# A change to a kernel

A Trainium2 kernel in Tile for eight cores. Each change is traced through the code before it is run; then its result is given, and at the end why.

## The inputs

From the reference program:

~~~python
D_MODEL = 1024
BATCH = 1
SEQ = 512
DEPTH = 2
N_MIXERS = 2
EXPAND = 2
D_INNER = EXPAND * D_MODEL
M_HEADS = 4
M_HEAD_DIM = D_INNER // M_HEADS
CONV_WIDTH = 4
G_HEADS = 4
G_KEY_DIM = D_INNER // 2
G_KEY_HEAD = G_KEY_DIM // G_HEADS
G_VAL_HEAD = D_INNER // G_HEADS
G_GATE_RANK = 16
G_GATE_TAU = 16.0
G_IN_WIDTH = 2 * G_KEY_DIM + 2 * D_INNER + G_GATE_RANK
CHUNK = 64
NORM_EPS = 1e-6
N_MLSTM_LAYERS = (DEPTH + 1) // 2
N_GLA_LAYERS = DEPTH // 2
kernel_name = 'hybrid_mlstm_gla_sandwich'
_drawn_inputs = setup_float32
def setup_float32(seed: int = 0) -> dict:
    key = jax.random.key(0)
    ks = jax.random.split(key, 24)
    nA, nB, E, D = N_MLSTM_LAYERS, N_GLA_LAYERS, D_INNER, D_MODEL
    def nrm(k, shape, scale=1.0):
        return jax.random.normal(k, shape, jnp.float32) * scale
    f_bias = jnp.linspace(3.0, 6.0, M_HEADS, dtype=jnp.float32)[None, :] + nrm(ks[10], (nA, M_HEADS), 0.1)
    i_bias = nrm(ks[11], (nA, M_HEADS), 0.1)
    return {
        'x': nrm(ks[0], (BATCH, SEQ, D)),
        'pre_norm_w': 1.0 + nrm(ks[1], (DEPTH, D), 0.02),
        'post_norm_w': 1.0 + nrm(ks[2], (DEPTH, D), 0.02),
        'm_w_in': nrm(ks[3], (nA, D, 2 * E), D ** -0.5),
        'm_conv_w': nrm(ks[4], (nA, CONV_WIDTH, E), CONV_WIDTH ** -0.5),
        'm_conv_b': nrm(ks[5], (nA, E), 0.02),
        'm_wq': nrm(ks[6], (nA, M_HEADS, M_HEAD_DIM, M_HEAD_DIM), M_HEAD_DIM ** -0.5),
        'm_wk': nrm(ks[7], (nA, M_HEADS, M_HEAD_DIM, M_HEAD_DIM), M_HEAD_DIM ** -0.5),
        'm_wv': nrm(ks[8], (nA, M_HEADS, M_HEAD_DIM, M_HEAD_DIM), M_HEAD_DIM ** -0.5),
        'm_w_gate': nrm(ks[9], (nA, 3 * E, 2 * M_HEADS), 0.1 * (3 * E) ** -0.5),
        'm_b_gate': jnp.concatenate([i_bias, f_bias], axis=-1),
        'm_norm_w': 1.0 + nrm(ks[12], (nA, E), 0.02),
        'm_skip': 1.0 + nrm(ks[13], (nA, E), 0.02),
        'm_w_out': nrm(ks[14], (nA, E, D), E ** -0.5),
        'g_w_in': nrm(ks[15], (nB, D, G_IN_WIDTH), D ** -0.5),
        'g_w_gate_up': nrm(ks[16], (nB, G_GATE_RANK, G_KEY_DIM), G_GATE_RANK ** -0.5),
        'g_b_gate': nrm(ks[17], (nB, G_KEY_DIM), 0.1),
        'g_norm_w': 1.0 + nrm(ks[18], (nB, E), 0.02),
        'g_w_out': nrm(ks[19], (nB, E, D), E ** -0.5),
    }
def setup_float32(seed=0):
    import zlib
    import numpy as np
    out = dict(_drawn_inputs(seed))
    spreads = {}
    factors = {}
    for name, (base, spread) in spreads.items():
        noise = np.random.default_rng([zlib.crc32(name.encode()), seed]).standard_normal(out[name].shape)
        drawn = base * np.exp(spread * noise) if base else spread * noise
        out[name] = __import__('jax').numpy.asarray(drawn.astype(out[name].dtype))
    for name, factor in factors.items():
        out[name] = (out[name] * factor).astype(out[name].dtype)
    return out
def setup_inputs():
    return {k: jnp.asarray(v).astype(jnp.bfloat16) for k, v in setup_float32(0).items()}
~~~

## The kernel

This version passes the check below.

~~~python
import math
import concourse.bass as bass
from concourse import mybir
from concourse.replica_groups import get_cc_xor_peer_info
ACT = mybir.ActivationFunctionType
ALU = mybir.AluOpType
AX = mybir.AxisListType
ET = mybir.EngineType
BF = mybir.dt.bfloat16
F32 = mybir.dt.float32
HEAD = ("core_a", "core_b")
ALL = ("core_a", "core_b", "hbm")
GROUPS = [list(range(8))]
EPS = 1e-6
T16 = 1.0 / 16
LNEXP = "natural_log_exp_and_others"
def input_shard_spec():
    return {
        "m_conv_w": (None, None, ALL),
        "m_conv_b": (None, ALL),
        "m_wq": (None, HEAD, None, None),
        "m_wk": (None, HEAD, None, None),
        "m_wv": (None, HEAD, None, None),
        "m_norm_w": (None, ALL),
        "m_skip": (None, ALL),
        "g_w_gate_up": (None, None, ALL),
        "g_b_gate": (None, ALL),
        "g_norm_w": (None, ALL),
    }
def kernel(tc, ins, outs):
    nc = tc.nc
    out = outs[0]
    ds = bass.ds
    with (
        tc.sbuf_pool(name="sb", bufs=1) as sb,
        tc.sbuf_pool(name="wk", bufs=2) as wk,
        tc.psum_pool(name="pa", bufs=6) as pa,
        tc.psum_pool(name="pm", bufs=1) as pm,
        tc.psum_pool(name="pw", bufs=1) as pwp,
        tc.manual_schedule(engines={ET.PE, ET.Activation, ET.DVE, ET.SP}),
    ):
        body(nc, tc, ins, out, ds, sb, wk, pa, pm, pwp)
def body(nc, tc, ins, out, ds, sb, wk, pa, pm, pwp):
    V, S, P, G = nc.vector, nc.scalar, nc.tensor, nc.gpsimd
    def big(shape=(128, 512), dt=F32):
        return pa.tile(list(shape), dt, name="a", tag="a")
    def after(inst, *earlier):
        for e in earlier:
            tc.add_manual_dep(inst.ins, e.ins.name, mybir.DependencyInfo(mybir.DependencyClass.Sync, mybir.DependencyReason.DATA), reason="dma order")
        return inst
    def kp(ap):
        return ap.rearrange("(k p) e -> p k e", p=128)
    def to_peer(cc, *sends):
        for arm in tc.SwitchCoreId([ET.Pool], n=128):
            pi = get_cc_xor_peer_info(arm.logical, 1)
            for dst, src, sem in sends:
                cc.remote_dma(dst, src, remote_sem=sem, pid=pi.peer_pid, routing_id=pi.peer_routing_id, dma_engine_mask=pi.peer_dma_mask)
        for dst, _, sem in sends:
            cc.wait_inc(sem, bin(pi.peer_dma_mask).count("1"), acquire=[dst])
    zz = sb.tile([128, 512], BF, name="zz")
    V.memset(zz[:], 0.0)
    idf = sb.tile([128, 128], F32, name="idf")
    G.memset(idf[:], 0.0)
    G.affine_select(out=idf[:], in_=idf[:], pattern=[[-1, 128]], compare_op=ALU.not_equal, fill=1.0, base=0, channel_multiplier=1)
    idb = sb.tile([128, 128], BF, name="idb")
    V.tensor_copy(out=idb[:], in_=idf[:])
    epst = sb.tile([128, 1], F32, name="epst")
    V.memset(epst[:], EPS)
    onf = sb.tile([128, 128], F32, name="onf")
    V.memset(onf[:], 1.0)
    onb = sb.tile([128, 128], BF, name="onb")
    V.memset(onb[:], 1.0)
    pk = sb.tile([128, 4, 516], BF, name="pk")
    pk2 = sb.tile([128, 4, 516], BF, name="pk2")
    V.memset(pk[:, :, 0:4], 0.0)
    xt = sb.tile([128, 4, 1024], BF, name="xt", tag="T_xt")
    v0 = sb.tile([8, 128], BF, name="v0")
    def load_x(n):
        return nc.sync.dma_start(out=xt[:, n, :], in_=ins["x"][0, n * 128:(n + 1) * 128, :])
    load_x(0)
    nc.sync.dma_start(out=v0[:], in_=ins["pre_norm_w"][0].rearrange("(r c) -> r c", c=128))
    lastx = load_x(1)
    v1 = sb.tile([5, 256], BF, name="v1")
    nc.sync.dma_start(out=v1[0:4, :], in_=ins["m_conv_w"][0])
    nc.sync.dma_start(out=v1[4:5, :], in_=ins["m_conv_b"][:, :])
    gpid = nc.gpsimd.partition_id()
    pid = nc.sync.partition_id()
    def offs(p):
        r = p % 2
        return p * 256, (p // 2) * 512 + (256 - r * 256), r * 256, 256 - r * 256
    own, _, lo, lx = offs(pid)
    gown, goth, glo, _ = offs(gpid)
    wu = sb.tile([128, 8, 256], BF, name="wu", tag="T_wu")
    win = kp(ins["m_w_in"][0])
    for h in range(2):
        nc.sync.dma_start(out=wu[:, 4 * h:4 * h + 4, :], in_=win[:, 4 * h:4 * h + 4, ds(own, 256)])
        load_x(2 + h)
    wg = sb.tile([128, 3, 4, 8], BF, name="wg")
    gw = ins["m_w_gate"][0].rearrange("(i h) g -> i h g", i=3)
    for o, c in ((gown, 0), (goth, 2)):
        for i in range(3):
            after(G.dma_start(out=wg[:, i, c:c + 2, :], in_=gw[i, ds(o, 256), :].rearrange("(k p) g -> p k g", p=128)), lastx)
    bgr = sb.tile([128, 8], BF, name="bgr")
    G.dma_start(out=bgr[:], in_=ins["m_b_gate"][0].partition_broadcast(128))
    v2 = sb.tile([16, 128], BF, name="v2")
    r = 0
    for src, rows in (
        (ins["m_norm_w"][0], 2), (ins["m_skip"][0], 2), (ins["g_norm_w"][0], 2), (ins["pre_norm_w"][1], 8),
    ):
        G.dma_start(out=v2[r:r + rows, :], in_=src.rearrange("(r c) -> r c", c=128))
        r += rows
    wq = sb.tile([128, 4, 256], BF, name="wq", tag="T_wq")
    wkk = sb.tile([128, 4, 256], BF, name="wkk", tag="T_wkk")
    wv = sb.tile([128, 4, 256], BF, name="wv")
    wqo = sb.tile([128, 2, 256], BF, name="wqo", tag="T_wqo")
    wko = sb.tile([128, 2, 256], BF, name="wko", tag="T_wko")
    wvo = sb.tile([128, 2, 256], BF, name="wvo", tag="T_wvo")
    for t, o, nm in ((wq, wqo, "m_wq"), (wkk, wko, "m_wk"), (wv, wvo, "m_wv")):
        a = kp(ins[nm][0, 0, ds(lo, 256), :])
        nc.sync.dma_start(out=t[:, 0:2, :], in_=a[:, :, ds(lo, 256)])
        nc.sync.dma_start(out=o[:], in_=a[:, :, ds(lx, 256)])
    wz = sb.tile([128, 8, 256], BF, name="wz", tag="T_wz")
    for t, nm in ((wq, "m_wq"), (wkk, "m_wk"), (wv, "m_wv")):
        nc.sync.dma_start(out=t[:, 2:4, :], in_=kp(ins[nm][0, 0, ds(lx, 256), :])[:, :, ds(lo, 256)])
    nc.sync.dma_start(out=wz[:], in_=win[:, :, ds(own + 2048, 256)])
    wo = sb.tile([128, 16, 1024], BF, name="wo")
    wod, wo_n = [], [0]
    def load_wo(n):
        for _ in range(n):
            c = wo_n[0]
            wo_n[0] += 1
            wod.append(after(
                nc.sync.dma_start(out=wo[:, c:c + 1, :], in_=kp(ins["m_w_out"][0, 128 * c:128 * (c + 1), :])),
                *wod[-2:-1]))
    xo = sb.tile([128, 512], BF, name="xo")
    pw = sb.tile([128, 2, 512], BF, name="pw")
    for h in range(2):
        nc.sync.dma_start(out=pw[h * 64:(h + 1) * 64, :, :], in_=ins["post_norm_w"][:, h * 512:(h + 1) * 512].partition_broadcast(64))
        nc.sync.dma_start(out=xo[h * 64:(h + 1) * 64, :], in_=ins["x"][0, ds(pid * 64, 64), h * 512:(h + 1) * 512])
    load_wo(4)
    o512 = sb.tile([128, 128], BF, name="o512")
    G.memset(o512[:], 1.0 / 512)
    tri = sb.tile([128, 128], F32, name="tri")
    G.affine_select(out=tri[:], in_=onf[:], pattern=[[1, 128]], compare_op=ALU.is_ge, fill=0.0, base=0, channel_multiplier=-1)
    zr = sb.tile([128, 512], F32, name="zr", tag="T_zr")
    G.memset(zr[:], 0.0)
    mbig = sb.tile([128, 128], F32, name="mbig")
    G.tensor_scalar(out=mbig[:], in0=tri[:], scalar1=-1e30, scalar2=1e30, op0=ALU.mult, op1=ALU.add)
    bg = sb.tile([128, 4, 2, 2], F32, name="bg")
    for u in range(2):
        G.tensor_scalar(out=bg[:, :, u, :], in0=bgr[:].rearrange("p (g h) -> p h g", g=2), scalar1=0.125, scalar2=None, op0=ALU.mult)
    comb = sb.tile([128, 128], F32, name="comb")
    G.memset(comb[:], 0.0)
    for b in (0, 64, -64):
        G.affine_select(out=comb[:], in_=comb[:], pattern=[[-1, 128]], compare_op=ALU.not_equal, fill=1.0 / 1024, base=b, channel_multiplier=1)
    trm = sb.tile([128, 128], F32, name="trm")
    G.tensor_scalar(out=trm[:], in0=tri[:], scalar1=-1.0, scalar2=None, op0=ALU.add)
    tri16 = sb.tile([128, 128], F32, name="tri16")
    G.tensor_scalar(out=tri16[:], in0=tri[:], scalar1=T16, scalar2=None, op0=ALU.mult)
    mcum = sb.tile([128, 128], BF, name="mcum")
    G.tensor_copy(out=mcum[:], in_=tri[:])
    mend = sb.tile([128, 128], BF, name="mend")
    G.tensor_scalar(out=mend[:], in0=tri[:], scalar1=-1.0, scalar2=1.0, op0=ALU.mult, op1=ALU.add)
    mmid = sb.tile([128, 128], BF, name="mmid")
    m64 = sb.tile([128, 128], BF, name="m64")
    for h in range(2):
        c = slice(64 * h, 64 * h + 64)
        G.tensor_tensor(out=mmid[:, c], in0=tri[:, c], in1=tri[:, 64 * h + 31:64 * h + 32].to_broadcast([128, 64]), op=ALU.subtract)
    t63 = tri[:, 63:64].to_broadcast([128, 64])
    G.tensor_tensor(out=m64[:, 0:64], in0=t63, in1=tri[:, 0:64], op=ALU.subtract)
    G.tensor_tensor(out=m64[:, 64:128], in0=tri[:, 64:128], in1=t63, op=ALU.subtract)
    o16 = sb.tile([128, 1], F32, name="o16")
    G.memset(o16[:], 0.0)
    G.affine_select(out=o16[:], in_=o16[:], pattern=[[-1, 1]], compare_op=ALU.not_equal, fill=1.0, base=-16, channel_multiplier=1)
    gr = sb.tile([128, 8, 32], BF, name="gr")
    G.memset(gr[:], 0.0)
    gup = sb.tile([128, 128], BF, name="gup")
    G.memset(gup[:], 0.0)
    apart = sb.tile([128, 1280], BF, name="apart")
    G.memset(apart[64:128, 0:512], 0.0)
    def warm(n, rhs=None):
        p = pwp.tile([128, 512], F32, name="w", tag="w")
        for _ in range(n):
            P.matmul(p[:], lhsT=zz[:, 0:128], rhs=zz[:] if rhs is None else rhs, start=True, stop=True)
    def rms_scale(ssq_ap, name, scale, n=1):
        l = wk.tile([128, n], F32, name="l" + name, tag="rl")
        S.activation(l[:], ssq_ap, ACT.Ln, bias=epst[:], scale=scale)
        e = wk.tile([128, n], F32, name="e" + name, tag="re")
        S.activation(e[:], l[:], ACT.Exp, scale=-0.5)
        return e
    S.preload_act_table_set(LNEXP)
    pre0 = sb.tile([128, 8], F32, name="pre0")
    cv = sb.tile([128, 2, 5], F32, name="cv")
    dg = sb.tile([128, 8, 128], BF, name="dg")
    ss = sb.tile([128, 4], F32, name="ss")
    hT = sb.tile([128, 8, 512], BF, name="hT", tag="T_hT")
    sqa = sb.tile([128, 1024], BF, name="sqa")
    sqb = sb.tile([128, 1024], BF, name="sqb")
    px = [[big((128, 4, 256), BF) for _ in range(2)] for _ in range(2)]
    pu = [big(), big()]
    def square(n):
        if n % 2 == 0:
            V.tensor_tensor_reduce(out=sqa[:], in0=xt[:, n, :], in1=xt[:, n, :], scale=1.0, scalar=0.0, op0=ALU.mult, op1=ALU.add, accum_out=ss[:, n:n + 1])
        else:
            S.activation(sqb[:], xt[:, n, :], ACT.Square, accum_out=ss[:, n:n + 1])
    def x_trans(n):
        for k in range(8):
            P.transpose(px[n // 2][k // 4][:, k % 4, (n % 2) * 128:(n % 2) * 128 + 128], xt[:, n, k * 128:(k + 1) * 128], idb[:])
    def x_evict(t, *ks):
        for k in ks:
            o, i_ = hT[:, k, 256 * t:256 * t + 256], px[t][k // 4][:, k % 4, :]
            if k < 4:
                V.tensor_scalar(out=o, in0=i_, scalar1=pre0[:, k:k + 1], scalar2=None, op0=ALU.mult)
            else:
                S.activation(o, i_, ACT.Copy, scale=pre0[:, k:k + 1])
    def u_own(t, *ks):
        for k in ks:
            for b in range(2):
                P.matmul(pu[b][:, 256 * t:256 * t + 256], lhsT=wu[:, k, b * 128:(b + 1) * 128], rhs=hT[:, k, 256 * t:256 * t + 256], start=(k == 0), stop=(k == 7))
    warm(6)
    square(0)
    x_trans(0)
    warm(1)
    pv0 = pm.tile([128, 8], BF, name="pv0", tag="m")
    P.transpose(pv0[:], v0[:], idb[0:8, 0:8])
    V.tensor_copy(out=pre0[:], in_=pv0[:])
    square(1)
    x_trans(1)
    x_evict(0, 0, 1, 2, 3, 4, 5, 6, 7)
    warm(1)
    pv1 = pm.tile([128, 2, 8], BF, name="pv1", tag="m")
    for b in range(2):
        P.transpose(pv1[:, b, 0:5], v1[:, b * 128:(b + 1) * 128], idb[0:5, 0:5])
    V.tensor_copy(out=cv[:], in_=pv1[:, :, 0:5])
    square(2)
    u_own(0, 0, 1, 2, 3)
    for b in range(2):
        for j in range(4):
            if b == 0:
                V.tensor_scalar(out=dg[:, j, :], in0=idb[:], scalar1=cv[:, b, j:j + 1], scalar2=None, op0=ALU.mult)
            else:
                S.activation(dg[:, 4 + j, :], idb[:], ACT.Copy, scale=cv[:, b, j:j + 1])
    x_trans(2)
    u_own(0, 4, 5, 6, 7)
    warm(1)
    square(3)
    x_trans(3)
    l = wk.tile([128, 4], F32, name="lx", tag="rl")
    S.activation(l[:], ss[:], ACT.Ln, bias=epst[:], scale=1.0 / 1024)
    rs = sb.tile([128, 4], BF, name="rs")
    S.activation(rs[:], l[:], ACT.Exp, scale=-0.5)
    x_evict(1, 0, 1, 2, 3, 4, 5, 6, 7)
    warm(1)
    idv = idf[:].unsqueeze(1).to_broadcast([128, 4, 128])
    dr = sb.tile([128, 4, 128], BF, name="dr")
    V.tensor_tensor(out=dr[:], in0=idb[:].unsqueeze(1).to_broadcast([128, 4, 128]), in1=rs[:].unsqueeze(2).to_broadcast([128, 4, 128]), op=ALU.mult)
    u_own(1, 0, 1, 2, 3, 4)
    prb = big()
    P.matmul(prb[:], lhsT=onb[:], rhs=dr[:].rearrange("p a b -> p (a b)"), start=True, stop=True)
    u_own(1, 5, 6, 7)
    rb = sb.tile([128, 512], F32, name="rb", tag="T_rb")
    S.activation(rb[:], prb[:], ACT.Copy)
    S.preload_act_table_set("silu_and_others")
    def proj(w, col, n_k, rhs):
        p = big()
        for k in range(n_k):
            P.matmul(p[:], lhsT=w[:, k, col:col + 128], rhs=rhs(k), start=(k == 0), stop=(k == n_k - 1))
        return p
    def hk0(k):
        return hT[:, k, :]
    def wtrans(nm, w, o):
        p = big((128, 4, 256), BF)
        for e in range(4):
            for d in range(2):
                P.transpose(p[:, e, d * 128:(d + 1) * 128], w[:, d, e * 128:(e + 1) * 128] if e < 2 else o[:, d, (e - 2) * 128:(e - 1) * 128], idb[:])
        return sb.tile([128, 4, 256], BF, name="wT" + nm, tag="T_wT" + nm), p
    wT = [wtrans("q", wq, wqo), wtrans("k", wkk, wko), wtrans("v", wv, wvo)]
    for b in range(2):
        V.tensor_tensor(out=pk[:, b, 4:516], in0=pu[b][:], in1=rb[:], op=ALU.mult)
    for t, p in wT:
        V.tensor_copy(out=t[:], in_=p[:])
    for b in range(2):
        pc = big()
        for j in range(4):
            P.matmul(pc[:], lhsT=dg[:, b * 4 + j, :], rhs=pk[:, b, 1 + j:513 + j], start=(j == 0), stop=(j == 3))
        S.activation(pk[:, 2 + b, 4:516], pc[:], ACT.Silu, bias=cv[:, b, 4:5])
    S.preload_act_table_set(LNEXP)
    qk = sb.tile([128, 4, 512], BF, name="qk", tag="T_qk")
    qk2 = sb.tile([128, 4, 512], BF, name="qk2", tag="T_qk2")
    glr = sb.tile([128, 8, 8], F32, name="glr")
    rec = sb.tile([128, 3, 8, 64], BF, name="rec", tag="T_rec")
    bcr = sb.tile([128, 2, 2, 8, 64], BF, name="bcr", tag="T_bcr")
    cm = tc.collective(replica_groups=GROUPS, shared_outs=[pk2[:], glr[:], qk2[:], rec[:], bcr[:]], sems=7)
    cc = cm.__enter__()
    sm = cc.sems
    to_peer(cc, *[(pk2[:, 2 * h:2 * h + 2], pk[:, 2 * h:2 * h + 2], sm[h]) for h in range(2)])
    def uT(d, a, n):
        return (pk if d < 2 else pk2)[:, d % 2, 4 + a:4 + a + n]
    def uck(d):
        return (pk if d < 2 else pk2)[:, 2 + d % 2, 4:516]
    pqk = [big() for _ in range(4)]
    def qk_mm(i, *d_s):
        w = wq if i < 2 else wkk
        for d in d_s:
            P.matmul(pqk[i][:], lhsT=w[:, d, (i % 2) * 128:(i % 2) * 128 + 128], rhs=uck(d), start=(d == 0), stop=(d == 3))
    pg = pm.tile([128, 2, 2, 8], F32, name="pg", tag="m")
    for d in range(2):
        for i in range(2):
            for e in range(4):
                P.matmul(pg[:, 0, d, :], lhsT=wT[i][0][:, e, d * 128:(d + 1) * 128], rhs=wg[:, i, e, :], start=(i + e == 0), stop=(i == 1 and e == 3))
        for e in range(4):
            P.matmul(pg[:, 1, d, :], lhsT=wT[2][0][:, e, d * 128:(d + 1) * 128], rhs=wg[:, 2, e, :], start=(e == 0), stop=(e == 3))
    wgd = sb.tile([128, 4, 4, 2, 2], BF, name="wgd")
    for u in range(2):
        V.tensor_copy(out=wgd[:, :, :, u, :], in_=pg[:].rearrange("p a d (g h) -> p (a d) h g", g=2))
    for i in range(4):
        qk_mm(i, 0)
    pgt = pm.tile([128, 4, 16], F32, name="pgt", tag="m")
    for t in range(4):
        for i in range(4):
            s = (0, 1, 2, 3)[i]
            P.matmul(pgt[:, t, :], lhsT=pk[:, s, 4 + t * 128:4 + (t + 1) * 128], rhs=wgd[:, (s + 2) % 4].rearrange("p a b c -> p (a b c)"), start=(i == 0), stop=(i == 3))
    gl = sb.tile([128, 8, 4, 2], F32, name="gl")
    V.tensor_tensor(
        out=gl[:], in0=pgt[:].rearrange("p t (s g) -> p s t g", g=2),
        in1=bg[:].rearrange("p h u g -> p (h u) g").unsqueeze(2).to_broadcast([128, 8, 4, 2]), op=ALU.add)
    inc = cc.remote_dma_broadcast_einops(glr[:], gl[:].rearrange("p s t g -> p (s t g)"), remote_sem=sm[2], rearrange="R p (S f) -> S p R f", sizes={"f": 8})
    cc.wait_inc(sm[2], inc, acquire=[glr[:]])
    for i in range(4):
        qk_mm(i, 1)
    pv2 = pm.tile([128, 16], BF, name="pv2", tag="m")
    P.transpose(pv2[:, 0:14], v2[0:14, :], idb[0:14, 0:14])
    vec = sb.tile([128, 14], F32, name="vec")
    V.tensor_copy(out=vec[:], in_=pv2[:, 0:14])
    mns, gnw, pre1 = sb.tile([128, 4], F32, name="mns"), vec[:, 4:6], vec[:, 6:14]
    V.tensor_scalar(out=mns[:], in0=vec[:, 0:4], scalar1=0.5, scalar2=None, op0=ALU.mult)
    ucs = sb.tile([128, 2, 512], BF, name="ucs", tag="T_ucs")
    for b in range(2):
        G.tensor_scalar(out=ucs[:, b, :], in0=pk[:, 2 + b, 4:516], scalar1=mns[:, 2 + b:3 + b], scalar2=None, op0=ALU.mult)
    gs = sb.tile([128, 4, 2], F32, name="gs")
    for i in (0, 2, 1, 3):
        qk_mm(i, 2, 3)
        if i < 2:
            S.activation(qk[:, i, :], pqk[i][:], ACT.Copy)
        else:
            V.tensor_copy(out=qk[:, i, :], in_=pqk[i][:])
        if i == 2:
            V.tensor_reduce(out=gs[:].rearrange("p a b -> p (a b)"), in_=glr[:].rearrange("p r f -> p f r"), axis=AX.X, op=ALU.add)
            ga = sb.tile([128, 4], F32, name="ga")
            V.scalar_tensor_tensor(out=ga[:], in0=gs[:, :, 1], scalar=-1.0, in1=gs[:, :, 1], op0=ALU.mult, op1=ALU.max)
    S.activation(ga[:], ga[:], ACT.Exp, scale=-1.0)
    S.activation(ga[:], ga[:], ACT.Ln, bias=1.0)
    lf = sb.tile([128, 4], F32, name="lf")
    V.scalar_tensor_tensor(out=lf[:], in0=gs[:, :, 1], scalar=0.0, in1=ga[:], op0=ALU.min, op1=ALU.subtract)
    to_peer(cc, (qk2[:], qk[:], sm[3]))
    wod.append(cc.last_trigger)
    load_wo(12)
    S.preload_act_table_set("exp_and_others")
    vs = sb.tile([128, 4, 256], BF, name="vs", tag="T_vs")
    pvs = [big((128, 2, 256)) for _ in range(2)]
    def v_blk0(*bs):
        for s in bs:
            for d in range(4):
                P.matmul(pvs[s // 2][:, s % 2, :], lhsT=uT(d, s * 128, 128), rhs=wv[:, d, :], start=(d == 0), stop=(d == 3))
    v_blk0(0, 1)
    S.activation(vs[:, 0:2, :], pvs[0][:], ACT.Copy)
    lfs = sb.tile([128, 4], F32, name="lfs")
    V.tensor_tensor_scan(out=lfs[:], data0=lf[:], data1=zr[:, 0:4], initial=0.0, op0=ALU.add, op1=ALU.add)
    pF = pm.tile([128, 4], F32, name="pF", tag="m")
    P.matmul(pF[:], lhsT=trm[:], rhs=lf[:], start=True, stop=False)
    P.matmul(pF[:], lhsT=onf[:], rhs=lfs[:], start=False, stop=True)
    fs = sb.tile([128, 4], F32, name="fs")
    aa = sb.tile([128, 4], F32, name="aa")
    V.tensor_sub(out=aa[:], in0=gs[:, :, 0], in1=pF[:])
    V.tensor_copy(out=fs[:], in_=pF[:])
    df = sb.tile([128, 4, 128], F32, name="df", tag="T_df")
    G.tensor_tensor(out=df[:], in0=idv, in1=fs[:].unsqueeze(2).to_broadcast([128, 4, 128]), op=ALU.mult)
    da = sb.tile([128, 4, 128], BF, name="da", tag="T_da")
    pA = big()
    ms = sb.tile([128, 4, 128], F32, name="ms", tag="T_ms")
    msf = ms[:].rearrange("p a b -> p (a b)")
    md = sb.tile([128, 4, 128], F32, name="md", tag="T_md")
    v_blk0(2)
    for h in range(2):
        b = slice(2 * h, 2 * h + 2)
        V.tensor_tensor(out=da[:, b], in0=idb[:].unsqueeze(1).to_broadcast([128, 2, 128]), in1=aa[:, b].unsqueeze(2).to_broadcast([128, 2, 128]), op=ALU.mult)
        P.matmul(pA[:, 256 * h:256 * h + 256], lhsT=onb[:], rhs=da[:, b].rearrange("p a b -> p (a b)"), start=True, stop=True)
    aw = sb.tile([128, 4], F32, name="aw")
    V.tensor_scalar(out=aw[:], in0=aa[:], scalar1=-0.5 * math.log(512.0), scalar2=None, op0=ALU.add)
    v_blk0(3)
    S.activation(vs[:, 2:4, :], pvs[1][:], ACT.Copy)
    V.tensor_tensor_scan(out=msf[:, 0:256], data0=pA[:, 0:256], data1=zr[:, 0:256], initial=0.0, op0=ALU.max, op1=ALU.max)
    V.tensor_tensor_scan(out=msf[:, 256:512], data0=pA[:, 256:512], data1=zr[:, 0:256], initial=msf[:, 255:256], op0=ALU.max, op1=ALU.max)
    for h in range(2):
        b = slice(2 * h, 2 * h + 2)
        V.tensor_tensor(out=md[:, b], in0=ms[:, b], in1=mbig[:].unsqueeze(1).to_broadcast([128, 2, 128]), op=ALU.add)
    ws = []
    for j in range(4):
        n = 512 - 128 * j
        w = sb.tile([128, n], F32, name=f"w{j}", tag=f"w{j}")
        if j < 3:
            S.activation(w[:, 128:n], msf[:, 128 * (j + 1):512], ACT.Exp, bias=aw[:, j:j + 1], scale=-1.0)
        S.activation(w[:, 0:128], md[:, j, :], ACT.Exp, bias=aw[:, j:j + 1], scale=-1.0)
        ws.append(w)
    pS = [big() for _ in range(4)]
    def s_mm(j, src, first):
        n = 512 - 128 * j
        for e in range(2):
            P.matmul(pS[j][:, 0:n], lhsT=src[:, 2 + e, j * 128:(j + 1) * 128], rhs=src[:, e, 128 * j:512], start=(first and e == 0), stop=(not first and e == 1))
    for j in range(4):
        s_mm(j, qk, True)
    sws = []
    for j in range(4):
        n = 512 - 128 * j
        s_mm(j, qk2, False)
        sw = sb.tile([128, n], BF, name=f"sw{j}", tag=f"sw{j}")
        V.tensor_tensor(out=sw[:], in0=pS[j][:, 0:n], in1=ws[j][:], op=ALU.mult)
        sws.append(sw)
    pFb = big()
    P.matmul(pFb[:], lhsT=onf[:], rhs=df[:].rearrange("p a b -> p (a b)"), start=True, stop=True)
    em = sb.tile([128, 512], F32, name="em", tag="T_em")
    V.tensor_tensor(out=em[:], in0=pFb[:], in1=msf, op=ALU.add)
    V.tensor_scalar(out=em[:], in0=em[:], scalar1=-40.0, scalar2=None, op0=ALU.max)
    S.activation(em[:], em[:], ACT.Exp, scale=-2.0)
    zt = [sb.tile([128, 512], F32, name=f"zt{b}", tag=f"T_wT{'qk'[b]}") for b in range(2)]
    sz = sb.tile([128, 2, 512], BF, name="sz", tag="T_sz")
    bc = sb.tile([128, 2, 2, 512], BF, name="bc", tag="T_bc")
    pz = [big()]
    def z_mm(b, *ks):
        for k in ks:
            P.matmul(pz[b][:], lhsT=wz[:, k, 128 * b:128 * b + 128], rhs=hT[:, k, :], start=(k == 0), stop=(k == 7))
    def z_act(b):
        V.tensor_tensor(out=zt[b][:], in0=pz[b][:], in1=rb[:], op=ALU.mult)
    def z_tanh(b):
        S.activation(sz[:, b, :], zt[b][:], ACT.Tanh, scale=0.5)
    def z_use(b):
        V.scalar_tensor_tensor(out=sz[:, b, :], in0=sz[:, b, :], scalar=1.0, in1=zt[b][:], op0=ALU.add, op1=ALU.mult)
        V.tensor_scalar(out=bc[:, b, 0, :], in0=sz[:, b, :], scalar1=mns[:, b:b + 1], scalar2=None, op0=ALU.mult)
        V.tensor_tensor(out=bc[:, b, 1, :], in0=ucs[:, b, :], in1=sz[:, b, :], op=ALU.mult)
        inc = cc.remote_dma_broadcast_einops(bcr[:, b], bc[:, b], remote_sem=sm[5 + b], rearrange="R p c (S t) -> S p c R t")
        cc.wait_inc(sm[5 + b], inc, acquire=[bcr[:, b]])
        return cc.last_trigger
    z_mm(0, 0, 1)
    pd, pn0, pn1 = big(), big(), big()
    for x, p in enumerate((pd, pn0, pn1)):
        for j in range(4):
            P.matmul(p[:, 128 * j:512], lhsT=onb[:] if x == 0 else vs[:, j, 128 * x - 128:128 * x], rhs=sws[j][:], start=(j == 0), stop=(j == 3))
    pay = sb.tile([128, 3, 512], BF, name="pay", tag="T_pay")
    d2 = sb.tile([128, 512], F32, name="d2", tag="T_da")
    S.activation(d2[:], pd[:], ACT.Square)
    V.tensor_tensor(out=pay[:, 2, :], in0=d2[:], in1=em[:], op=ALU.max)
    S.activation(pay[:, 0, :], pn0[:], ACT.Copy)
    V.tensor_copy(out=pay[:, 1, :], in_=pn1[:])
    inc = cc.remote_dma_broadcast_einops(rec[:], pay[:], remote_sem=sm[4], rearrange="R p c (S t) -> S p c R t")
    cc.wait_inc(sm[4], inc, acquire=[rec[:]])
    z_mm(0, 2, 3, 4, 5, 6, 7)
    z_act(0)
    z_tanh(0)
    pz.append(big())
    z_mm(1, 0, 1, 2, 3, 4, 5, 6, 7)
    z_use(0)
    z_act(1)
    gin = kp(ins["g_w_in"][0])
    gq = sb.tile([128, 8, 128], BF, name="gq", tag="T_wq")
    gk = sb.tile([128, 8, 128], BF, name="gk", tag="T_wkk")
    gv = sb.tile([128, 8, 256], BF, name="gv", tag="T_wz")
    gz = sb.tile([128, 8, 256], BF, name="gz", tag="T_wu")
    junk = sb.tile([128, 512], F32, name="junk", tag="T_ms")
    s4 = sb.tile([128, 12], F32, name="s4")
    s5 = sb.tile([128, 12], F32, name="s5")
    fin = sb.tile([128, 2, 8, 256], BF, name="fin", tag="T_xt")
    def head_mean(src, name, p):
        i = 0
        for k in range(2):
            v = src[:, k].rearrange("p (h c) t -> p c h t", c=2)
            for c in range(2):
                P.matmul(p[:], lhsT=o512[:], rhs=v[:, c], start=(i == 0), stop=(i == 3))
                i += 1
        return p
    def hb(ap):
        return ap.unsqueeze(2).to_broadcast([128, 4, 2, 64])
    def hv(ap):
        return ap.rearrange("p (h c) t -> p h c t", c=2)
    sqn = sb.tile([128, 2, 8, 64], BF, name="sqn", tag="T_sqn")
    for k in range(2):
        V.tensor_tensor(out=sqn[:, k], in0=rec[:, k], in1=rec[:, k], op=ALU.mult)
    pmu = head_mean(rec[:, 0:2], "pmu", pm.tile([128, 4, 64], F32, name="pmu", tag="m"))
    pms = head_mean(sqn, "pms", big((128, 4, 64)))
    mu2 = sb.tile([128, 4, 64], F32, name="mu2")
    S.activation(mu2[:], pmu[:], ACT.Square)
    mu = sb.tile([128, 4, 64], BF, name="mu")
    S.activation(mu[:], pmu[:], ACT.Copy)
    z_tanh(1)
    S.preload_act_table_set(LNEXP)
    dn = rec[:, 2].rearrange("p (h c) t -> p c h t", c=2)[:, 0]
    epd = sb.tile([128, 4, 64], F32, name="epd")
    V.tensor_scalar(out=epd[:], in0=dn, scalar1=EPS, scalar2=None, op0=ALU.mult)
    va = sb.tile([128, 4, 64], F32, name="va", tag="T_va")
    yT = sb.tile([128, 2, 8, 64], BF, name="yT", tag="T_yT")
    V.tensor_tensor(out=va[:], in0=pms[:], in1=mu2[:], op=ALU.subtract)
    V.scalar_tensor_tensor(out=va[:], in0=va[:], scalar=0.0, in1=epd[:], op0=ALU.max, op1=ALU.add)
    rst = sb.tile([128, 4, 64], BF, name="rst", tag="T_rst")
    S.activation(va[:], va[:], ACT.Ln)
    S.activation(rst[:], va[:], ACT.Exp, scale=-0.5)
    for k in range(2):
        G.tensor_tensor(out=hv(yT[:, k]), in0=hv(rec[:, k]), in1=hb(mu[:]), op=ALU.subtract)
    ztrig = z_use(1)
    cm.__exit__(None, None, None)
    for k in range(2):
        V.tensor_tensor(out=yT[:, k], in0=yT[:, k], in1=bcr[:, k, 0], op=ALU.mult)
        V.tensor_tensor(out=hv(yT[:, k]), in0=hv(yT[:, k]), in1=hb(rst[:]), op=ALU.mult)
        V.tensor_tensor(out=yT[:, k], in0=yT[:, k], in1=bcr[:, k, 1], op=ALU.add)
    after(nc.sync.dma_start(out=gr[:, :, 0:16], in_=gin[:, :, 6144:6160]), ztrig)
    nc.sync.dma_start(out=gq[:], in_=gin[:, :, ds(pid * 128, 128)])
    nc.sync.dma_start(out=gk[:], in_=gin[:, :, ds(pid * 128 + 1024, 128)])
    for g in range(4):
        nc.sync.dma_start(out=gup[32 * g:32 * g + 16, :], in_=ins["g_w_gate_up"][0])
    nc.sync.dma_start(out=gup[16:17, :], in_=ins["g_b_gate"][0:1, :])
    nc.sync.dma_start(out=gz[:], in_=gin[:, :, ds(own + 4096, 256)])
    go = sb.tile([128, 16, 1024], BF, name="go")
    god = [nc.sync.dma_start(out=gv[:], in_=gin[:, :, ds(own + 2048, 256)])]
    def load_go(n, depth, *first):
        for i in range(n):
            c = len(god) - 1
            d = nc.sync.dma_start(out=go[:, c:c + 1, :], in_=kp(ins["g_w_out"][0, 128 * c:128 * (c + 1), :]))
            god.append(after(d, *(first if i == 0 and first else god[-depth:-depth + 1])))
    load_go(2, 9)
    warm(13, sqn[:, 0].rearrange("p r t -> p (r t)"))
    V.memset(fin[:], 0.0)
    CUT = ((0, 224), (224, 448), (448, 512))
    def out_proj(y, w):
        ps = [big((128, hi - lo_)) for lo_, hi in CUT]
        def part(c, k):
            lo_, hi = CUT[c]
            for r_ in range(8):
                for h in range(2):
                    P.matmul(ps[c][64 * h:64 * h + 64, :], lhsT=y[:, k, r_, :], rhs=w[:, 2 * r_ + k, 512 * h + lo_:512 * h + hi], start=(k + r_ == 0), stop=(k == 1 and r_ == 7))
        for c, k in ((0, 0), (1, 0), (0, 1), (1, 1), (2, 0), (2, 1)):
            part(c, k)
        return ps
    def part_sums(c, ps, l, tp, s):
        lo_, hi = CUT[c]
        S.activation(junk[:, lo_:hi], ps[c][:], ACT.Square, accum_out=s[:, 4 * c:4 * c + 1])
        V.tensor_tensor(out=tp[:, lo_:hi], in0=ps[c][:], in1=pw[:, l, lo_:hi], op=ALU.mult)
    S.activation(junk[:], xo[:], ACT.Square, accum_out=s4[:, 3:4])
    po = out_proj(yT, wo)
    tp = sb.tile([128, 512], F32, name="tp", tag="T_md")
    jk2 = sb.tile([128, 512], F32, name="jk2", tag="T_em")
    jk3 = sb.tile([128, 512], F32, name="jk3", tag="w0")
    for c, (lo_, hi) in enumerate(CUT):
        part_sums(c, po, 0, tp, s4)
        S.activation(jk3[:, lo_:hi], tp[:, lo_:hi], ACT.Square, accum_out=s4[:, 4 * c + 1:4 * c + 2])
        V.tensor_tensor_reduce(out=jk2[:, lo_:hi], in0=tp[:, lo_:hi], in1=xo[:, lo_:hi], scale=2.0, scalar=0.0, op0=ALU.mult, op1=ALU.add, accum_out=s4[:, 4 * c + 2:4 * c + 3])
    warm(3)
    pc = pm.tile([128, 4], F32, name="pc", tag="m")
    for c in range(3):
        P.matmul(pc[:, 0:4 - (c > 0)], lhsT=comb[:], rhs=s4[:, 4 * c:4 * c + 4 - (c > 0)], start=(c == 0), stop=(c == 2))
    r1 = rms_scale(pc[:, 0:1], "o0", 1.0)
    c4 = sb.tile([128, 4], F32, name="c4")
    V.tensor_copy(out=c4[:], in_=pc[:])
    cq = sb.tile([128, 2], F32, name="cq")
    V.scalar_tensor_tensor(out=cq[:, 0:1], in0=c4[:, 1:2], scalar=r1[:], in1=c4[:, 2:3], op0=ALU.mult, op1=ALU.add)
    V.scalar_tensor_tensor(out=cq[:, 1:2], in0=cq[:, 0:1], scalar=r1[:], in1=c4[:, 3:4], op0=ALU.mult, op1=ALU.add)
    V.tensor_scalar(out=cq[:, 1:2], in0=cq[:, 1:2], scalar1=0.0, scalar2=None, op0=ALU.max)
    x1 = sb.tile([128, 512], F32, name="x1")
    V.scalar_tensor_tensor(out=x1[:], in0=tp[:], scalar=r1[:], in1=xo[:], op0=ALU.mult, op1=ALU.add)
    r2 = rms_scale(cq[:, 1:2], "h1", 1.0)
    warm(6)
    hx = sb.tile([128, 512], BF, name="hx")
    V.tensor_scalar(out=hx[:], in0=x1[:], scalar1=r2[:], scalar2=None, op0=ALU.mult)
    hg = sb.tile([128, 2, 8, 4, 64], BF, name="hg", tag="T_hT")
    ho = sb.tile([128, 2, 4, 64], BF, name="ho")
    ph = big((128, 4, 2, 64), BF)
    for j in range(4):
        P.transpose(ph[:, j].rearrange("p a b -> p (a b)"), hx[:, j * 128:(j + 1) * 128], idb[:])
    for h in range(2):
        V.tensor_tensor(
            out=ho[:, h], in0=ph[:, :, h, :],
            in1=pre1[:, 4 * h:4 * h + 4].unsqueeze(2).to_broadcast([128, 4, 64]), op=ALU.mult)
    hgs = [hg[:, h] for h in range(2)]
    with tc.collective(replica_groups=GROUPS, shared_outs=[hg[:]], sems=2) as cc:
        sems = cc.sems
        incs = [cc.remote_dma_broadcast_einops(hgs[h], ho[:, h], remote_sem=sems[h], repeat="R p k t -> S p R k t") for h in range(2)]
        atrig = cc.last_trigger
        for h in range(2):
            cc.wait_inc(sems[h], incs[h], acquire=[hgs[h]])
    warm(6)
    load_go(11, 3, atrig)
    def h1(k):
        return hg[:, k // 4, :, k % 4, :]
    pr = big()
    pgg = [big((128, 2, 128)) for _ in range(2)]
    pq, pkk = big(), big()
    def r_mm(k):
        g = k % 4
        P.matmul(pr[32 * g:32 * g + 32, :], lhsT=gr[:, k, :], rhs=h1(k), start=(k < 4), stop=(k >= 4))
    def one(p, w, k):
        P.matmul(p[:], lhsT=w[:, k, :], rhs=h1(k), start=(k == 0), stop=(k == 7))
    def qk1(*ks):
        for k in ks:
            one(pq, gq, k)
            one(pkk, gk, k)
    for k in range(4):
        r_mm(k)
    qk1(0, 1)
    for k in range(4, 8):
        r_mm(k)
    rsb = sb.tile([128, 512], BF, name="rsb", tag="T_va")
    mn = sb.tile([128, 4, 128], BF, name="mn", tag="T_df")
    ab = sb.tile([128, 4, 128], F32, name="ab", tag="T_rb")
    mi = sb.tile([128, 4, 128], F32, name="mi", tag="T_zr")
    hb2 = [slice(0, 2), slice(2, 4)]
    for t in range(2):
        V.tensor_scalar(out=rsb[:, 256 * t:256 * t + 256], in0=pr[:, 256 * t:256 * t + 256], scalar1=o16[:], scalar2=None, op0=ALU.add)
    qk1(2)
    for t in range(2):
        for b in range(2):
            c = 256 * t + 128 * b
            P.matmul(pgg[t][:, b, :], lhsT=rsb[:, c:c + 128], rhs=gup[:], start=True, stop=True)
    for t in range(2):
        S.activation(ab[:, hb2[t]], pgg[t][:], ACT.Abs)
    for t in range(2):
        V.tensor_scalar(out=mi[:, hb2[t]], in0=pgg[t][:], scalar1=0.0, scalar2=None, op0=ALU.min)
    for t in range(2):
        S.activation(ab[:, hb2[t]], ab[:, hb2[t]], ACT.Exp, scale=-1.0)
    for t in range(2):
        S.activation(ab[:, hb2[t]], ab[:, hb2[t]], ACT.Ln, bias=1.0)
        V.tensor_tensor(out=mn[:, hb2[t]], in0=mi[:, hb2[t]], in1=ab[:, hb2[t]], op=ALU.subtract)
    for k in range(3, 8):
        one(pq, gq, k)
    vv = sb.tile([128, 4, 256], BF, name="vv", tag="T_yT")
    def v_blk(p, b, lo_=0, hi=8):
        for k in range(lo_, hi):
            for h in range(2):
                P.matmul(p[64 * h:64 * h + 64, b % 2, :], lhsT=hg[:, k // 4, 2 * b + h, k % 4, :], rhs=gv[:, k, :], start=(k == 0), stop=(k == 7))
    pv_0 = pm.tile([128, 2, 256], F32, name="pv_0", tag="m")
    def bt(name, tag=None):
        return sb.tile([128, 512], BF, name=name, tag=tag or name)
    eq, ek, eql, ekl, e64 = bt("eq", "T_wqo"), bt("ek", "T_wko"), bt("eql", "T_wvo"), bt("ekl"), bt("e64")
    qo, ko, ql, kl, x64 = bt("qo", "T_wTq"), bt("ko", "T_wTk"), bt("ql", "T_wTv"), bt("kl", "w0"), bt("x64", "sw0")
    fe = sb.tile([128, 4], F32, name="fe")
    def ex(dst, p, s=T16):
        S.activation(dst, p[:].rearrange("p a b -> p (a b)"), ACT.Exp, scale=s)
    def halves(t, u):
        return t[:].rearrange("p (b u t) -> p b u t", u=2, t=64)[:, :, u, :]
    pcu, pen, pmid, p64 = [big((128, 4, 128)) for _ in range(4)]
    for t in range(2):
        for p, m in ((pcu, mcum), (pen, mend), (pmid, mmid), (p64, m64)):
            for b in (2 * t, 2 * t + 1):
                P.matmul(p[:, b, :], lhsT=mn[:, b, :], rhs=m[:], start=True, stop=True)
    q1 = sb.tile([128, 512], BF, name="q1", tag="T_da")
    k1 = sb.tile([128, 512], BF, name="k1", tag="T_vs")
    V.tensor_copy(out=q1[:], in_=pq[:])
    for k in range(3, 8):
        one(pkk, gk, k)
    V.tensor_copy(out=k1[:], in_=pkk[:])
    ex(eq[:], pcu)
    S.activation(fe[:], pcu[:, :, 127], ACT.Exp, scale=T16)
    ex(ek[:], pen)
    ex(eql[:], pmid)
    ex(ekl[:], pmid, -T16)
    ex(e64[:], p64)
    V.tensor_tensor(out=qo[:], in0=q1[:], in1=eq[:], op=ALU.mult)
    V.tensor_tensor(out=ko[:], in0=k1[:], in1=ek[:], op=ALU.mult)
    kx = {}
    for (i, j, src) in ((2, 0, None), (3, 1, None), (3, 0, (2, 0))):
        t = sb.tile([128, 128], BF, name=f"kx{i}{j}")
        V.tensor_scalar(out=t[:], in0=ko[:, j * 128:(j + 1) * 128] if src is None else kx[src][:], scalar1=fe[:, i - 1:i], scalar2=None, op0=ALU.mult)
        kx[(i, j)] = t
    V.tensor_tensor(out=ql[:], in0=q1[:], in1=eql[:], op=ALU.mult)
    V.tensor_tensor(out=kl[:], in0=k1[:], in1=ekl[:], op=ALU.mult)
    V.tensor_tensor(out=halves(x64, 0), in0=halves(k1, 0), in1=halves(e64, 0), op=ALU.mult)
    V.tensor_tensor(out=halves(x64, 1), in0=halves(q1, 1), in1=halves(e64, 1), op=ALU.mult)
    v_blk(pv_0, 0)
    v_blk(pv_0, 1)
    pv_1 = pwp.tile([128, 2, 256], F32, name="pv_1", tag="w")
    pof = [big((128, 3, 128)), big((128, 3, 128))]
    offb = ((1, 0), (2, 0), (3, 0), (2, 1), (3, 1), (3, 2))
    for x, (i, j) in enumerate(offb):
        l = ko[:, 128 * j:128 * j + 128] if i == j + 1 else kx[(i, j)][:]
        P.matmul(pof[x // 3][:, x % 3, :], lhsT=l, rhs=qo[:, i * 128:(i + 1) * 128], start=True, stop=True)
    for x in range(2):
        S.activation(apart[:, 512 + 384 * x:896 + 384 * x], pof[x][:].rearrange("p a b -> p (a b)"), ACT.Copy, scale=T16)
    v_blk(pv_1, 2, 0, 4)
    pdi = big((128, 4, 128))
    for j in range(4):
        c0 = 128 * j
        for (r0, t0, l, rr) in (
            (0, 0, kl[:, c0:c0 + 64], ql[:, c0:c0 + 64]),
            (64, 64, kl[:, c0 + 64:c0 + 128], ql[:, c0 + 64:c0 + 128]),
            (0, 64, x64[:, c0:c0 + 64], x64[:, c0 + 64:c0 + 128]),
        ):
            P.matmul(pdi[r0:r0 + 64, j, t0:t0 + 64], lhsT=l, rhs=rr, start=True, stop=True)
    ad = apart[:, 0:512].rearrange("p (j t) -> p j t", j=4)
    V.tensor_tensor(out=ad[0:64], in0=pdi[0:64], in1=tri16[0:64, :].unsqueeze(1).to_broadcast([64, 4, 128]), op=ALU.mult)
    adi = V.tensor_tensor(out=ad[64:128, :, 64:128], in0=pdi[64:128, :, 64:128], in1=tri16[64:128, 64:128].unsqueeze(1).to_broadcast([64, 4, 64]), op=ALU.mult)
    S.preload_act_table_set("silu_and_others")
    S.activation(vv[:, 0:2, :], pv_0[:], ACT.Copy)
    arec = sb.tile([128, 1280], BF, name="arec", tag="T_qk2")
    b1r = sb.tile([128, 2, 8, 64], BF, name="b1r", tag="T_bcr")
    ro = sb.tile([128, 2, 8, 64], BF, name="ro", tag="T_rec")
    sg = sb.tile([128, 2, 512], BF, name="sg", tag="T_sz")
    b1 = sb.tile([128, 2, 512], BF, name="b1", tag="T_bc")
    oy = sb.tile([128, 2, 512], BF, name="oy", tag="T_pay")
    a2a = "R p (S t) -> S p R t"
    pgz = [big()]
    def gz_mm(d, *ks):
        for k in ks:
            P.matmul(pgz[d][:], lhsT=gz[:, k, d * 128:d * 128 + 128], rhs=h1(k), start=(k == 0), stop=(k == 7))
    def gz_act(d):
        S.activation(sg[:, d, :], pgz[d][:], ACT.Silu)
        V.tensor_scalar(out=b1[:, d, :], in0=sg[:, d, :], scalar1=gnw[:, d:d + 1], scalar2=None, op0=ALU.mult)
    with tc.collective(replica_groups=GROUPS, shared_outs=[arec[:], b1r[:], ro[:], fin[:]], sems=7) as cc:
        sm = cc.sems
        acol = (slice(512, 1280), slice(0, 512))
        to_peer(cc, *[(arec[:, c], apart[:, c], sm[x]) for x, c in ((0, acol[0]), (6, acol[1]))])
        load_go(3, 2, adi)
        v_blk(pv_1, 2, 4, 8)
        v_blk(pv_1, 3)
        S.activation(vv[:, 2:4, :], pv_1[:], ACT.Copy)
        gz_mm(0, *range(4))
        pgz.append(big())
        py = [big(), big()]
        def o_mm(e, c, n, j, t, start, stop):
            P.matmul(py[e][:, 128 * t:128 * t + 128 * n], lhsT=vv[:, j, e * 128:(e + 1) * 128], rhs=arec[:, c:c + 128 * n], start=start, stop=stop)
        for c in acol:
            V.tensor_tensor(out=arec[:, c], in0=arec[:, c], in1=apart[:, c], op=ALU.add)
        for e in range(2):
            o_mm(e, 512, 3, 0, 1, True, False)
            o_mm(e, 896, 2, 1, 2, False, False)
            o_mm(e, 1152, 1, 2, 3, False, False)
        for e in range(2):
            for j in range(4):
                o_mm(e, 128 * j, 1, j, j, False, j == 3)
        S.activation(oy[:, 0, :], py[0][:], ACT.Copy)
        V.tensor_copy(out=oy[:, 1, :], in_=py[1][:])
        inc = cc.remote_dma_broadcast_einops(ro[:], oy[:], remote_sem=sm[2], rearrange="R p c (S t) -> S p c R t")
        cc.wait_inc(sm[2], inc, acquire=[ro[:]])
        gz_mm(0, 4, 5, 6, 7)
        gz_act(0)
        inc = cc.remote_dma_broadcast_einops(b1r[:, 0], b1[:, 0, :], remote_sem=sm[1], rearrange=a2a)
        cc.wait_inc(sm[1], inc, acquire=[b1r[:, 0]])
        gz_mm(1, *range(8))
        S.activation(sg[:, 1, :], pgz[1][:], ACT.Silu)
        sq1 = sb.tile([128, 2, 8, 64], BF, name="sq1", tag="T_sqn")
        for k in range(2):
            V.tensor_tensor(out=sq1[:, k], in0=ro[:, k], in1=ro[:, k], op=ALU.mult)
        V.tensor_scalar(out=b1[:, 1, :], in0=sg[:, 1, :], scalar1=gnw[:, 1:2], scalar2=None, op0=ALU.mult)
        S.preload_act_table_set(LNEXP)
        inc = cc.remote_dma_broadcast_einops(b1r[:, 1], b1[:, 1, :], remote_sem=sm[3], rearrange=a2a)
        cc.wait_inc(sm[3], inc, acquire=[b1r[:, 1]])
        warm(4)
        pr1 = head_mean(sq1, "pr1", pm.tile([128, 4, 64], F32, name="pr1", tag="m"))
        va1 = sb.tile([128, 4, 64], F32, name="va1", tag="T_va")
        rst1 = sb.tile([128, 4, 64], BF, name="rst1", tag="T_rst")
        S.activation(va1[:], pr1[:], ACT.Ln, bias=epst[:])
        S.activation(rst1[:], va1[:], ACT.Exp, scale=-0.5)
        y1 = sb.tile([128, 2, 8, 64], BF, name="y1", tag="T_ms2")
        V.tensor_tensor(out=y1[:, 0], in0=ro[:, 0], in1=b1r[:, 0], op=ALU.mult)
        for k in range(2):
            V.tensor_tensor(out=hv(y1[:, k]), in0=hv(ro[:, k] if k else y1[:, k]), in1=hb(rst1[:]), op=ALU.mult)
        V.tensor_tensor(out=y1[:, 1], in0=y1[:, 1], in1=b1r[:, 1], op=ALU.mult)
        warm(4, sq1[:, 0].rearrange("p r t -> p (r t)"))
        po1 = out_proj(y1, go)
        tp1 = sb.tile([128, 512], F32, name="tp1", tag="T_md")
        for c in range(3):
            part_sums(c, po1, 1, tp1, s5)
        pc1 = pm.tile([128, 1], F32, name="pc1", tag="m")
        for x in range(3):
            P.matmul(pc1[:], lhsT=comb[:], rhs=s5[:, 4 * x:4 * x + 1], start=(x == 0), stop=(x == 2))
        r3 = rms_scale(pc1[:], "o1", 1.0)
        xb = sb.tile([128, 2, 256], BF, name="xb")
        for c in range(2):
            x_ = slice(256 * c, 256 * c + 256)
            V.scalar_tensor_tensor(out=xb[:, c, :], in0=tp1[:, x_], scalar=r3[:], in1=x1[:, x_], op0=ALU.mult, op1=ALU.add)
            S.activation(fin[:, c, 0, :], xb[:, c, :], ACT.Copy)
        for arm in tc.SwitchCoreId([ET.Pool], n=128):
            me = arm.logical % 8
            peers = [get_cc_xor_peer_info(arm.logical, r_) for r_ in range(1, 8)]
            for c in range(2):
                if me:
                    pi = peers[me - 1]
                    cc.remote_dma(fin[:, c, me, :], xb[:, c, :], remote_sem=sm[4 + c], pid=pi.peer_pid, routing_id=pi.peer_routing_id, dma_engine_mask=pi.peer_dma_mask)
                else:
                    cc.wait_inc(sm[4 + c], sum(bin(p.peer_dma_mask).count("1") for p in peers), acquire=[fin[:, c, 1:8, :]])
    ov = out[0].rearrange("(r t) (h c f) -> h c t r f", t=64, h=2, c=2)
    for c in range(2):
        for h in range(2):
            nc.sync.dma_start(out=ov[h, c], in_=fin[64 * h:64 * h + 64, c])
~~~

## The check

Each version is built for the chip and then run in the instruction-level simulator with its race detector on. The run must end, and the outputs must be finite and agree with the reference within bounds. A version can fail by a data race, a semaphore race, a deadlock, NaN or inf, wrong values, a read of memory that it has not written, or a refusal by the build. The simulator fills memory that was never written with NaN and refuses most reads of bytes that still belong to an earlier tile. Tile gives a tile its slot at its first write; tiles of one tag take their slots in the order in which the code first writes them, while other ready work may be reordered; a deadlock over slots is found when the kernel is built. The race detector takes semaphore waits and drains, with what follows from them, as order. Queue order serves between TensorE's matmuls and transposes, except in the row-tile case below; on another engine it does not order a compute instruction's write after an earlier compute instruction's read, whatever the distance. It also counts as data races, when nothing orders them, two engines on one PSUM bank and 32-partition quadrant, reads included; two matmuls from different row tiles of one tiling mode into one bank and quadrant; and two Pool instructions in which different Q7 cores both read or both write the same 16 partitions, the cores being counted from each operand's start partition. A wait on an engine's compute instruction covers its earlier compute instructions. Most reads of SBUF or PSUM bytes last written under another tensor's name are refused, padding included.

## Change 1, to the kernel above

~~~diff
--- before.py
+++ after.py
@@ -535,7 +535,7 @@
             for r_ in range(8):
                 for h in range(2):
                     P.matmul(ps[c][64 * h:64 * h + 64, :], lhsT=y[:, k, r_, :], rhs=w[:, 2 * r_ + k, 512 * h + lo_:512 * h + hi], start=(k + r_ == 0), stop=(k == 1 and r_ == 7))
-        for c, k in ((0, 0), (1, 0), (0, 1), (1, 1), (2, 0), (2, 1)):
+        for c, k in ((0, 0), (1, 0), (2, 0), (0, 1), (1, 1), (2, 1)):
             part(c, k)
         return ps
     def part_sums(c, ps, l, tp, s):
@@ -740,25 +740,27 @@
         gz_act(0)
         inc = cc.remote_dma_broadcast_einops(b1r[:, 0], b1[:, 0, :], remote_sem=sm[1], rearrange=a2a)
         cc.wait_inc(sm[1], inc, acquire=[b1r[:, 0]])
+        S.preload_act_table_set(LNEXP)
         gz_mm(1, *range(8))
-        S.activation(sg[:, 1, :], pgz[1][:], ACT.Silu)
+        ez = sb.tile([128, 512], F32, name="ez", tag="T_ms")
+        S.activation(ez[:], pgz[1][:], ACT.Exp, scale=-1.0)
+        S.activation(ez[:], ez[:], ACT.Ln, bias=1.0)
         sq1 = sb.tile([128, 2, 8, 64], BF, name="sq1", tag="T_sqn")
         for k in range(2):
             V.tensor_tensor(out=sq1[:, k], in0=ro[:, k], in1=ro[:, k], op=ALU.mult)
-        V.tensor_scalar(out=b1[:, 1, :], in0=sg[:, 1, :], scalar1=gnw[:, 1:2], scalar2=None, op0=ALU.mult)
-        S.preload_act_table_set(LNEXP)
-        inc = cc.remote_dma_broadcast_einops(b1r[:, 1], b1[:, 1, :], remote_sem=sm[3], rearrange=a2a)
-        cc.wait_inc(sm[3], inc, acquire=[b1r[:, 1]])
-        warm(4)
         pr1 = head_mean(sq1, "pr1", pm.tile([128, 4, 64], F32, name="pr1", tag="m"))
         va1 = sb.tile([128, 4, 64], F32, name="va1", tag="T_va")
         rst1 = sb.tile([128, 4, 64], BF, name="rst1", tag="T_rst")
         S.activation(va1[:], pr1[:], ACT.Ln, bias=epst[:])
         S.activation(rst1[:], va1[:], ACT.Exp, scale=-0.5)
+        S.activation(sg[:, 1, :], ez[:], ACT.Exp, scale=-1.0)
         y1 = sb.tile([128, 2, 8, 64], BF, name="y1", tag="T_ms2")
         V.tensor_tensor(out=y1[:, 0], in0=ro[:, 0], in1=b1r[:, 0], op=ALU.mult)
         for k in range(2):
             V.tensor_tensor(out=hv(y1[:, k]), in0=hv(ro[:, k] if k else y1[:, k]), in1=hb(rst1[:]), op=ALU.mult)
+        V.scalar_tensor_tensor(out=b1[:, 1, :], in0=pgz[1][:], scalar=gnw[:, 1:2], in1=sg[:, 1, :], op0=ALU.mult, op1=ALU.mult)
+        inc = cc.remote_dma_broadcast_einops(b1r[:, 1], b1[:, 1, :], remote_sem=sm[3], rearrange=a2a)
+        cc.wait_inc(sm[3], inc, acquire=[b1r[:, 1]])
         V.tensor_tensor(out=y1[:, 1], in0=y1[:, 1], in1=b1r[:, 1], op=ALU.mult)
         warm(4, sq1[:, 0].rearrange("p r t -> p (r t)"))
         po1 = out_proj(y1, go)
~~~

### Trace

1. The diff, in order.
 - `out_proj`: the part order changes from (0,0),(1,0),(0,1),(1,1),(2,0),(2,1) to (0,0),(1,0),(2,0),(0,1),(1,1),(2,1). It touches three "a" PSUM tiles, in both layers.
 - `S.preload_act_table_set(LNEXP)` moves ahead of `gz_mm(1, ...)`.
 - The Silu on `pgz[1]` becomes Exp then Ln into a new tile `ez`, [128,512] F32, pool `sb`, tag `T_ms`.
 - The old `b1[:, 1, :]` multiply, its broadcast on `sm[3]`, its wait and one `warm(4)` are removed from there.
 - `sg[:, 1, :]` becomes Exp of `-ez`, after `rst1`.
 - `b1[:, 1, :]` is a `scalar_tensor_tensor` on `pgz[1]`, `gnw` and `sg`. The `sm[3]` broadcast and wait follow it, before the `y1[:, 1]` multiply.

2. Does the new part order break accumulation? `start=(k + r_ == 0)` and `stop=(k == 1 and r_ == 7)` depend only on k and r_. For c=2, k=0, r_=0 starts, r_=1..7 add, and k=1, r_=7 stops. Each `ps[c]` is its own "a" tile, and two live tiles never share a bank. The matmuls of c=0 between c=2's halves therefore clear nothing of its. Within one tile, h=0 writes partitions 0..63 and h=1 writes 64..127, which are different quadrants, so each first matmul clears only its own bits. This closes.

3. Is the new formula the same value? `ez` = ln(1+exp(-z)); `sg` = exp(-ez) = 1/(1+exp(-z)). Then b1 = z·gnw·sg, which is silu(z)·gnw. Overflow would need z near -88, while z is a projection of a normalised row with weights of scale 1024^-0.5, so a few units. Finite and correct.

4. Is the new DVE operand mix legal? `pgz[1]` is the only PSUM tensor input, `sg` is bf16 in SBUF, and `gnw[:, 1:2]` is a [128,1] F32 slice of `vec`. The Trainium skill allows VectorE at most one PSUM tensor input, and pointer scalars do not count. Legal.

5. Does any Silu remain after the moved preload? `gz_act(0)` issues its Silu ahead of it, and everything ACT does after it is Exp, Ln, Square or Copy. This closes.

6. Does `pgz[1]`, now held longer, starve "a" (6 slots)? Its last reader is the `b1` instruction, written ahead of `po1 = out_proj(y1, go)`. At that point at most `pgz[1]` and the three `ps` tiles are needed, and the `b1` instruction does not need `po1`. No cycle here.

7. Who else holds tag `T_ms`? Pool `sb` is opened with `bufs=1`, so the tag has one slot. Its tiles are `ms`, then `junk = sb.tile([128, 512], F32, name="junk", tag="T_ms")`, and now `ez`. `ms` is last read through `msf` in the `em` add, so `junk` gets the slot at `S.activation(junk[:], xo[:], ACT.Square, accum_out=s4[:, 3:4])` in layer 0. Is `junk` finished before `ez`?
 `part_sums` writes `S.activation(junk[:, lo_:hi], ps[c][:], ACT.Square, accum_out=s[:, 4 * c:4 * c + 1])` on every call. It runs for c=0,1,2 with `po`, then again for c=0 (0:224), 1 (224:448), 2 (448:512) with `po1`. It is the same tile object, created once. Its last accessor is therefore the layer-1 call with c=2, and its release depends on that.

8. What does that late accessor need? It reads `po1[2]`, written from `y1[:, 1]`. That is multiplied by `b1r[:, 1]`, acquired on the `sm[3]` wait, whose data is the broadcast of `b1[:, 1, :]`. This reads `sg[:, 1, :]`, which reads `ez`. So `ez` must be written before `junk` can be released, and `ez` cannot have its slot until `junk` is released. Both sets of activations are also on ScalarE under `manual_schedule`, with `ez` earlier in the code.

9. Could the slot be given elsewhere? One buffer, one tag, equal sizes of 2048 bytes per partition: no second slot exists. `y1` uses `T_ms2`, a different tag, so it neither helps nor hurts. Reordering cannot help, because step 8 is a data dependence.

10. The rest, briefly: `sm[1]` and `sm[3]` keep one increment set and one wait each; the removed `warm(4)` carried no result. `ez` is written whole before its first read.

11. Weighing: the only fault found is the slot cycle `ez` → `junk` release → layer-1 `part_sums` → `y1` → `b1r[:, 1]` → `ez`. It holds on every schedule and is met before any simulation, when slots are assigned. The forecast is a deadlock found by the build.

Verdict before the run: it deadlocks (chance of passing: 3 in 100).

### Result

The version deadlocked.

~~~text
concourse.bass_interp.DeadlockException: Deadlock detected!
Tile ez_1836 (needed by I-1837, InstActivation from kernel.py::746) is waiting for a slot of tag 'T_ms' of pool 'sb' (bufs=1); all of that tag's slots are held by junk_1070.
If the tiles on a line above must be live at the same time, raise bufs= for their tag or give some of them another tag.
Core 0, ins I-1838, InstActivation from kernel.py::747 deadlocked waiting for instruction I-1837, InstActivation from kernel.py::746 to complete in instruction I-1838
Core 0, ins I-1849, InstActivation from kernel.py::754 deadlocked waiting for instruction I-1838, InstActivation from kernel.py::747 to start in instruction I-1849
Core 0, ins I-1850, InstActivation from kernel.py::755 deadlocked waiting for instruction I-1849, InstActivation from kernel.py::754 to complete in instruction I-1850
Core 0, ins I-1851, InstActivation from kernel.py::756 deadlocked waiting for instruction I-1838, InstActivation from kernel.py::747 to complete in instruction I-1851
Core 0, ins I-1851, InstActivation from kernel.py::756 deadlocked waiting for instruction I-1850, InstActivation from kernel.py::755 to start in instruction I-1851
Core 0, ins I-1854, InstTensorTensor from kernel.py::760 deadlocked waiting for instruction I-1850, InstActivation from kernel.py::755 to complete in instruction I-1854
Core 0, ins I-1855, InstTensorTensor from kernel.py::760 deadlocked waiting for instruction I-1850, InstActivation from kernel.py::755 to complete in instruction I-1855
Core 0, ins I-1855, InstTensorTensor from kernel.py::760 deadlocked waiting for instruction I-1854, InstTensorTensor from kernel.py::760 to start in instruction I-1855
Core 0, ins I-1856, InstTensorScalarPtr from kernel.py::761 deadlocked waiting for instruction I-1837, InstActivation from kernel.py::746 to complete in instruction I-1856
Core 0, ins I-1856, InstTensorScalarPtr from kernels/tile_own_5ebe
~~~

## Trying a fix

Step 8 found this cycle. The message's ez_1836 waits for the single slot of `T_ms`, held by junk_1070; I-1837 and I-1838 are the Exp and Ln of `ez`. `ez` needs another slot: that of `T_rb` has 2048 bytes and its last tile, `ab`, is finished.

~~~diff
--- before.py
+++ after.py
@@ -743,5 +743,5 @@
         S.preload_act_table_set(LNEXP)
         gz_mm(1, *range(8))
-        ez = sb.tile([128, 512], F32, name="ez", tag="T_ms")
+        ez = sb.tile([128, 512], F32, name="ez", tag="T_rb")
         S.activation(ez[:], pgz[1][:], ACT.Exp, scale=-1.0)
         S.activation(ez[:], ez[:], ACT.Ln, bias=1.0)
~~~

`ab` is last read when `mn` is formed, which needs nothing of `ez`, so its slot is released and the cycle is gone. `rb` and `ab` are the tag's only earlier tiles, both [128,512] F32 in size, so SBUF use stays the same. `pgz[1]` and three `ps` tiles fit in six PSUM slots, and `sm[3]` keeps one wait. A fault hidden in the moved lines remains possible but unlikely. Chance of passing: 93 in 100.

The patched version passed the check.

The pass confirms that the slot cycle is gone and that the rest of the change stands with it under the check; the patched version was not run on a chip. The patch cures the fault for the check. It keeps the whole change and gives up no overlap, since `ab` is last read when `mn` is formed. The slot of `T_zr`, whose last tile `mi` is last read there too, would be another place.

## Why change 1 failed

Under Tile's release rule a tile keeps its slot until its last accessor is done, and pool `sb` has `bufs=1`, so a later tile of the tag cannot be written if that accessor depends on it. Before the change the layer-1 Silu wrote straight into `sg`, and `junk` was the last tile of `T_ms`; nothing waited for its slot.

On a chip. The build stops while the instructions are being ordered, so no program exists and nothing reaches a chip.

The trace in hindsight. The forecast was right, and by the real cause. Steps 7 and 8 decided it: they followed `junk` into the second set of `part_sums` calls and then traced that access back to `ez`. The patched version differs from the failing one only in the tag of `ez`, and it passed.

To carry over. When a new tile borrows a tag that has no free slot, find the last access of the holder whose slot it needs, including calls of a helper that writes it again in a later layer. Check that this access does not wait for the new tile in any way, for example through data or, on an engine under `manual_schedule`, by coming later in the code than an instruction that needs the new tile.
